# How the hand-written scheduler turns dependency tokens into semaphore waits, for all five instruction streams of the fused two-block kernel

A Trainium2 kernel in raw Bass, reviewed for correctness before it was run.

## The reference

~~~python
import math
import jax, jax.numpy as jnp
from jax import lax
import numpy as np
D_MODEL = 2048
BATCH = 1
SEQ = 256
DEPTH = 1
N_Q_HEADS = 32
N_KV_HEADS = 4
GROUP = N_Q_HEADS // N_KV_HEADS
HEAD_DIM = 64
ATTN_WIDTH = N_Q_HEADS * HEAD_DIM
KV_WIDTH = N_KV_HEADS * HEAD_DIM
WINDOW = 128
BLOCK = 128
NEG_INF = -1e30
N_BUCKETS = 32
MAX_DISTANCE = 128
LRU_WIDTH = D_MODEL
LRU_BLOCKS = 16
LRU_BLOCK_W = LRU_WIDTH // LRU_BLOCKS
CONV_WIDTH = 4
LRU_C = 8.0
D_FF = 4 * D_MODEL
EPS = 1e-6
IN_SPLITS = (LRU_WIDTH, LRU_WIDTH, ATTN_WIDTH, KV_WIDTH, KV_WIDTH, D_MODEL, D_MODEL)
IN_WIDTH = sum(IN_SPLITS)
def _rms_norm(x, g):
    xf = x.astype(jnp.float32)
    y = xf * lax.rsqrt(jnp.mean(xf * xf, axis=-1, keepdims=True) + EPS)
    return (y * g.astype(jnp.float32)).astype(x.dtype)
def _modulate(h, shift, scale):
    return h * (1.0 + scale[:, None, :]) + shift[:, None, :]
def _causal_depthwise_conv(x, w, b):
    s = x.shape[1]
    xp = jnp.pad(x, ((0, 0), (CONV_WIDTH - 1, 0), (0, 0)))
    y = b
    for k in range(CONV_WIDTH):
        y = y + xp[:, k:k + s] * w[k]
    return y
def _rg_lru(x, wa, ba, wx, bx, lam):
    b_, s, w = x.shape
    xb = x.reshape(b_, s, LRU_BLOCKS, LRU_BLOCK_W)
    r = jax.nn.sigmoid(jnp.einsum("bshi,hij->bshj", xb, wa).reshape(b_, s, w) + ba)
    i = jax.nn.sigmoid(jnp.einsum("bshi,hij->bshj", xb, wx).reshape(b_, s, w) + bx)
    log_a = -LRU_C * r.astype(jnp.float32) * jax.nn.softplus(-lam.astype(jnp.float32))
    a = jnp.exp(log_a)
    mult = jnp.sqrt(-jnp.expm1(2.0 * log_a))
    mult = jnp.where(jnp.arange(s)[None, :, None] == 0, 1.0, mult)
    u = mult * (i * x).astype(jnp.float32)
    def step(h, au):
        a_t, u_t = au
        h = a_t * h + u_t
        return h, h
    h0 = jnp.zeros((b_, w), jnp.float32)
    _, hs = lax.scan(step, h0, (jnp.swapaxes(a, 0, 1), jnp.swapaxes(u, 0, 1)))
    return jnp.swapaxes(hs, 0, 1).astype(x.dtype)
def _t5_causal_bucket(rel):
    max_exact = N_BUCKETS // 2
    relf = jnp.maximum(rel, 1).astype(jnp.float32)
    large = max_exact + (jnp.log(relf / max_exact) / math.log(MAX_DISTANCE / max_exact)
                         * (N_BUCKETS - max_exact)).astype(jnp.int32)
    large = jnp.minimum(large, N_BUCKETS - 1)
    return jnp.where(rel < max_exact, rel, large)
def _band_bias_and_mask(rel_bias, n_blocks):
    qi = jnp.arange(BLOCK)[:, None]
    ki = jnp.arange(2 * BLOCK)[None, :]
    rel = qi + BLOCK - ki
    bucket = _t5_causal_bucket(jnp.maximum(rel, 0))
    bias = jnp.transpose(rel_bias[bucket], (2, 0, 1)).astype(jnp.float32)
    bias = bias.reshape(N_KV_HEADS, GROUP, BLOCK, 2 * BLOCK)
    kpos = jnp.arange(n_blocks)[:, None, None] * BLOCK - BLOCK + ki[None]
    valid = (kpos >= 0) & (rel[None] >= 0) & (rel[None] < WINDOW)
    return bias, valid
def _swa_sink_attention(q, k, v, sinks, rel_bias):
    b_, s, _ = q.shape
    n = s // BLOCK
    bias, valid = _band_bias_and_mask(rel_bias, n)
    q = q.reshape(b_, n, BLOCK, N_KV_HEADS, GROUP, HEAD_DIM)
    def band(t):
        t = t.reshape(b_, s, N_KV_HEADS, HEAD_DIM)
        tp = jnp.pad(t, ((0, 0), (BLOCK, 0), (0, 0), (0, 0)))
        tp = tp.reshape(b_, n + 1, BLOCK, N_KV_HEADS, HEAD_DIM)
        return jnp.concatenate([tp[:, :-1], tp[:, 1:]], axis=2)
    kb, vb = band(k), band(v)
    logits = jnp.einsum("bnqkgd,bnskd->bnkgqs", q, kb,
                        preferred_element_type=jnp.float32) * (HEAD_DIM ** -0.5)
    logits = jnp.where(valid[None, :, None, None], logits + bias[None, None], NEG_INF)
    sink = sinks.astype(jnp.float32).reshape(N_KV_HEADS, GROUP)[None, None, :, :, None, None]
    m = jnp.maximum(jnp.max(logits, axis=-1, keepdims=True), sink)
    e = jnp.exp(logits - m)
    p = e / (jnp.sum(e, axis=-1, keepdims=True) + jnp.exp(sink - m))
    o = jnp.einsum("bnkgqs,bnskd->bnqkgd", p.astype(vb.dtype), vb)
    return o.reshape(b_, s, ATTN_WIDTH)
def first_inputs(seed: int = 0) -> dict:
    key = jax.random.key(seed)
    ks = jax.random.split(key, 24)
    f32 = jnp.float32
    L, D = DEPTH, D_MODEL
    def nrm(k, shape, scale):
        return jax.random.normal(k, shape, f32) * scale
    a_c = jax.random.uniform(ks[12], (L, LRU_WIDTH), f32, 0.9, 0.999)
    a0 = a_c ** (1.0 / LRU_C)
    lam = jnp.log(a0) - jnp.log1p(-a0)
    return {
        "x": nrm(ks[0], (BATCH, SEQ, D), 1.0),
        "c": nrm(ks[1], (BATCH, D), 1.0),
        "w_ada": nrm(ks[2], (L, D, 6 * D), 0.5 * D ** -0.5),
        "b_ada": nrm(ks[3], (L, 6 * D), 0.02),
        "norm1_g": 1.0 + nrm(ks[4], (L, D), 0.02),
        "w_in": nrm(ks[5], (L, D, IN_WIDTH), D ** -0.5),
        "conv_w": nrm(ks[6], (L, CONV_WIDTH, LRU_WIDTH), CONV_WIDTH ** -0.5),
        "conv_b": nrm(ks[7], (L, LRU_WIDTH), 0.02),
        "lru_wa": nrm(ks[8], (L, LRU_BLOCKS, LRU_BLOCK_W, LRU_BLOCK_W), LRU_BLOCK_W ** -0.5),
        "lru_ba": nrm(ks[9], (L, LRU_WIDTH), 0.02),
        "lru_wx": nrm(ks[10], (L, LRU_BLOCKS, LRU_BLOCK_W, LRU_BLOCK_W), LRU_BLOCK_W ** -0.5),
        "lru_bx": nrm(ks[11], (L, LRU_WIDTH), 0.02),
        "lru_lambda": lam,
        "w_lru_out": nrm(ks[13], (L, LRU_WIDTH, D), LRU_WIDTH ** -0.5),
        "w_attn_out": nrm(ks[14], (L, ATTN_WIDTH, D), ATTN_WIDTH ** -0.5),
        "attn_sinks": nrm(ks[15], (L, N_Q_HEADS), 1.0),
        "rel_bias": nrm(ks[16], (N_BUCKETS, N_Q_HEADS), 0.5),
        "w_out": nrm(ks[17], (L, D, D), D ** -0.5),
        "norm2_g": 1.0 + nrm(ks[18], (L, D), 0.02),
        "w_ff1": nrm(ks[19], (L, D, D_FF), D ** -0.5),
        "w_ff2": nrm(ks[20], (L, D_FF, D), D_FF ** -0.5),
        "final_g": 1.0 + nrm(ks[21], (D,), 0.02),
    }
def first_block(x, c, w_ada, b_ada, norm1_g, w_in, conv_w, conv_b, lru_wa, lru_ba, lru_wx,
              lru_bx, lru_lambda, w_lru_out, w_attn_out, attn_sinks, rel_bias, w_out,
              norm2_g, w_ff1, w_ff2, final_g):
    split_idx = list(np.cumsum(IN_SPLITS)[:-1])
    c_act = jax.nn.silu(c)
    for l in range(DEPTH):
        mod = jnp.dot(c_act, w_ada[l]) + b_ada[l]
        shift1, scale1, gate1, shift2, scale2, gate2 = jnp.split(mod, 6, axis=-1)
        h = _modulate(_rms_norm(x, norm1_g[l]), shift1, scale1)
        proj = jnp.einsum("bsd,de->bse", h, w_in[l])
        lru_x, lru_gate, q, k, v, g_a, g_b = jnp.split(proj, split_idx, axis=-1)
        xc = _causal_depthwise_conv(lru_x, conv_w[l], conv_b[l])
        rec = _rg_lru(xc, lru_wa[l], lru_ba[l], lru_wx[l], lru_bx[l], lru_lambda[l])
        y_a = jnp.einsum("bsw,wd->bsd", rec * jax.nn.gelu(lru_gate, approximate=True),
                         w_lru_out[l])
        att = _swa_sink_attention(q, k, v, attn_sinks[l], rel_bias)
        y_b = jnp.einsum("bsw,wd->bsd", att, w_attn_out[l])
        merged = jax.nn.sigmoid(g_a) * y_a + jax.nn.sigmoid(g_b) * y_b
        x = x + gate1[:, None, :] * jnp.einsum("bsd,de->bse", merged, w_out[l])
        h2 = _modulate(_rms_norm(x, norm2_g[l]), shift2, scale2)
        ff = jnp.square(jax.nn.relu(jnp.einsum("bsd,df->bsf", h2, w_ff1[l])))
        x = x + gate2[:, None, :] * jnp.einsum("bsf,fd->bsd", ff, w_ff2[l])
    return _rms_norm(x, final_g)
DEPTH_2 = 2
HEAD_DIM_2 = 128
H_FOX = 6
H_DSA = 6
H_MEM = 4
D_FOX = H_FOX * HEAD_DIM_2
D_DSA = H_DSA * HEAD_DIM_2
D_MEMG = H_MEM * HEAD_DIM_2
D_MIX = D_FOX + D_DSA + D_MEMG
IDX_HEADS = 16
IDX_DIM = 64
INDEX_TOPK = 256
N_MEM = 256
Q_BLOCK = 128
ROPE_THETA = 10000.0
LN_EPS = 1e-5
ALPHA = (2 * DEPTH_2) ** 0.25
BETA = (8 * DEPTH_2) ** -0.25
NEG = -1e30
SPLITS = (
    D_FOX, D_FOX, D_FOX, D_FOX, H_FOX,
    D_DSA, D_DSA, D_DSA, D_DSA,
    IDX_HEADS * IDX_DIM, IDX_DIM, IDX_HEADS,
    D_MEMG, D_MEMG,
)
N_IN = sum(SPLITS)
def rope(x, pos):
    d = x.shape[-1]
    half = d // 2
    inv_freq = ROPE_THETA ** (-jnp.arange(half, dtype=jnp.float32) / half)
    ang = pos.astype(jnp.float32)[:, None] * inv_freq[None, :]
    cos = jnp.cos(ang)[None, :, None, :].astype(x.dtype)
    sin = jnp.sin(ang)[None, :, None, :].astype(x.dtype)
    x1, x2 = x[..., :half], x[..., half:]
    return jnp.concatenate([x1 * cos - x2 * sin, x2 * cos + x1 * sin], axis=-1)
def to_blocks(a):
    b, s = a.shape[0], a.shape[1]
    return jnp.moveaxis(a.reshape(b, s // Q_BLOCK, Q_BLOCK, *a.shape[2:]), 1, 0)
def from_blocks(a):
    a = jnp.moveaxis(a, 0, 1)
    return a.reshape(a.shape[0], a.shape[1] * a.shape[2], *a.shape[3:])
def fox_attention(q, k, v, cum_logf):
    b, s, h, d = q.shape
    scale = d ** -0.5
    key_pos = jnp.arange(s)
    c_keys = jnp.transpose(cum_logf, (0, 2, 1))
    q_pos = key_pos.reshape(s // Q_BLOCK, Q_BLOCK)
    def one_block(args):
        qb, cb, tb = args
        sc = jnp.einsum('bqhd,bkhd->bhqk', qb, k).astype(jnp.float32) * scale
        sc = sc + (jnp.transpose(cb, (0, 2, 1))[:, :, :, None] - c_keys[:, :, None, :])
        causal = tb[:, None] >= key_pos[None, :]
        sc = jnp.where(causal[None, None], sc, NEG)
        p = jax.nn.softmax(sc, axis=-1).astype(v.dtype)
        return jnp.einsum('bhqk,bkhd->bqhd', p, v)
    out = lax.map(one_block, (to_blocks(q), to_blocks(cum_logf), q_pos))
    return from_blocks(out)
def dsa_attention(q, k, v, q_idx, k_idx, w_idx):
    b, s, h, d = q.shape
    topk = min(INDEX_TOPK, s // 4)
    scale = d ** -0.5
    idx_scale = IDX_DIM ** -0.5
    key_pos = jnp.arange(s)
    q_pos = key_pos.reshape(s // Q_BLOCK, Q_BLOCK)
    def one_block(args):
        qb, qib, wb, tb = args
        rel = jax.nn.relu(jnp.einsum('bqhi,bki->bqhk', qib, k_idx).astype(jnp.float32) * idx_scale)
        score = jnp.einsum('bqhk,bqh->bqk', rel, wb.astype(jnp.float32))
        causal = tb[:, None] >= key_pos[None, :]
        score = jnp.where(causal[None], score, NEG)
        _, sel = lax.top_k(score, topk)
        valid = sel <= tb[None, :, None]
        kg = jax.vmap(lambda kk, ii: kk[ii])(k, sel)
        vg = jax.vmap(lambda vv, ii: vv[ii])(v, sel)
        sc = jnp.einsum('bqhd,bqkhd->bhqk', qb, kg).astype(jnp.float32) * scale
        sc = jnp.where(jnp.transpose(valid, (0, 1, 2))[:, None], sc, NEG)
        p = jax.nn.softmax(sc, axis=-1).astype(vg.dtype)
        return jnp.einsum('bhqk,bqkhd->bqhd', p, vg)
    out = lax.map(one_block, (to_blocks(q), to_blocks(q_idx), to_blocks(w_idx), q_pos))
    return from_blocks(out)
def memory_attention(q, k_mem, v_mem):
    scale = q.shape[-1] ** -0.5
    sc = jnp.einsum('bshd,bmhd->bhsm', q, k_mem).astype(jnp.float32) * scale
    p = jax.nn.softmax(sc, axis=-1).astype(v_mem.dtype)
    return jnp.einsum('bhsm,bmhd->bshd', p, v_mem)
def layer_norm(z, g, b):
    zf = z.astype(jnp.float32)
    mu = jnp.mean(zf, axis=-1, keepdims=True)
    var = jnp.mean(jnp.square(zf - mu), axis=-1, keepdims=True)
    out = (zf - mu) * lax.rsqrt(var + LN_EPS) * g.astype(jnp.float32) + b.astype(jnp.float32)
    return out.astype(z.dtype)
def hybrid_layer(x, mem, w_in, b_forget, w_mem_kv, w_out, ln_gain, ln_bias):
    b, s, _ = x.shape
    pos = jnp.arange(s)
    h = jnp.einsum('bsd,dn->bsn', x, w_in)
    offsets = np.cumsum(SPLITS)[:-1].tolist()
    (fq, fk, fv, fg, f_logit,
     dq, dk, dv, dg,
     iq, ik, iw,
     mq, mg) = jnp.split(h, offsets, axis=-1)
    heads = lambda t, nh: t.reshape(b, s, nh, HEAD_DIM_2)
    log_f = jax.nn.log_sigmoid(f_logit.astype(jnp.float32) + b_forget.astype(jnp.float32))
    cum_logf = jnp.cumsum(log_f, axis=1)
    y_fox = fox_attention(heads(fq, H_FOX), heads(fk, H_FOX), heads(fv, H_FOX), cum_logf)
    y_fox = y_fox.reshape(b, s, D_FOX) * jax.nn.silu(fg)
    q_idx = rope(iq.reshape(b, s, IDX_HEADS, IDX_DIM), pos)
    k_idx = rope(ik.reshape(b, s, 1, IDX_DIM), pos)[:, :, 0, :]
    w_idx = iw * (IDX_HEADS ** -0.5)
    y_dsa = dsa_attention(rope(heads(dq, H_DSA), pos), rope(heads(dk, H_DSA), pos), heads(dv, H_DSA),
                          q_idx, k_idx, w_idx)
    y_dsa = y_dsa.reshape(b, s, D_DSA) * jax.nn.silu(dg)
    kv = jnp.einsum('bmd,dn->bmn', mem, w_mem_kv)
    k_mem, v_mem = jnp.split(kv, 2, axis=-1)
    m = mem.shape[1]
    y_mem = memory_attention(heads(mq, H_MEM), k_mem.reshape(b, m, H_MEM, HEAD_DIM_2),
                             v_mem.reshape(b, m, H_MEM, HEAD_DIM_2))
    y_mem = y_mem.reshape(b, s, D_MEMG) * jax.nn.silu(mg)
    y = jnp.concatenate([y_fox, y_dsa, y_mem], axis=-1)
    y = jnp.einsum('bsn,nd->bsd', y, w_out)
    return layer_norm(ALPHA * x + y, ln_gain, ln_bias)
def second_inputs(seed: int = 0) -> dict:
    key = jax.random.key(seed)
    ks = jax.random.split(key, 8)
    x = jax.random.normal(ks[0], (BATCH, SEQ, D_MODEL), jnp.float32)
    mem = jax.random.normal(ks[1], (BATCH, N_MEM, D_MODEL), jnp.float32)
    w_in = jax.random.normal(ks[2], (DEPTH_2, D_MODEL, N_IN), jnp.float32) * D_MODEL ** -0.5
    b_forget = 3.0 + 0.5 * jax.random.normal(ks[3], (DEPTH_2, H_FOX), jnp.float32)
    w_mem_kv = jax.random.normal(ks[4], (DEPTH_2, D_MODEL, 2 * D_MEMG), jnp.float32) * D_MODEL ** -0.5
    w_out = jax.random.normal(ks[5], (DEPTH_2, D_MIX, D_MODEL), jnp.float32) * (D_MIX ** -0.5) * BETA
    ln_gain = 1.0 + 0.05 * jax.random.normal(ks[6], (DEPTH_2, D_MODEL), jnp.float32)
    ln_bias = 0.02 * jax.random.normal(ks[7], (DEPTH_2, D_MODEL), jnp.float32)
    return {"x": x, "mem": mem, "w_in": w_in, "b_forget": b_forget, "w_mem_kv": w_mem_kv,
            "w_out": w_out, "ln_gain": ln_gain, "ln_bias": ln_bias}
def second_block(x, mem, w_in, b_forget, w_mem_kv, w_out, ln_gain, ln_bias):
    h = x
    for l in range(DEPTH_2):
        h = hybrid_layer(h, mem, w_in[l], b_forget[l], w_mem_kv[l], w_out[l], ln_gain[l], ln_bias[l])
    return h
def setup_inputs(seed=0):
    out = dict(first_inputs(seed))
    for name, value in second_inputs(seed + 1).items():
        if name != "x":
            out[name + "_2"] = value
    return out
def reference(
    x, c, w_ada, b_ada, norm1_g, w_in, conv_w, conv_b, lru_wa, lru_ba, lru_wx, lru_bx,
    lru_lambda, w_lru_out, w_attn_out, attn_sinks, rel_bias, w_out, norm2_g, w_ff1, w_ff2,
    final_g, mem_2, w_in_2, b_forget_2, w_mem_kv_2, w_out_2, ln_gain_2, ln_bias_2,
):
    x = first_block(
        x, c, w_ada, b_ada, norm1_g, w_in, conv_w, conv_b, lru_wa, lru_ba, lru_wx, lru_bx,
        lru_lambda, w_lru_out, w_attn_out, attn_sinks, rel_bias, w_out, norm2_g, w_ff1, w_ff2,
        final_g,
    )
    return second_block(
        x, mem_2, w_in_2, b_forget_2, w_mem_kv_2, w_out_2, ln_gain_2, ln_bias_2,
    )
_drawn_inputs = setup_inputs
def setup_inputs(seed=0):
    import zlib
    import numpy as np
    out = dict(_drawn_inputs(seed))
    spreads = {}
    factors = {'norm1_g': 8.0,
     'conv_b': 5.41,
     'lru_wa': 2.68,
     'lru_ba': 8.0,
     'lru_bx': 8.0,
     'attn_sinks': 8.0,
     'rel_bias': 3.42,
     'norm2_g': 5.761,
     'final_g': 2.689,
     'mem_2': 3.666,
     'b_forget_2': 40.752,
     'w_mem_kv_2': 3.523}
    for name, (base, spread) in spreads.items():
        noise = np.random.default_rng([zlib.crc32(name.encode()), seed]).standard_normal(out[name].shape)
        drawn = base * np.exp(spread * noise) if base else spread * noise
        out[name] = __import__('jax').numpy.asarray(drawn.astype(out[name].dtype))
    for name, factor in factors.items():
        out[name] = (out[name] * factor).astype(out[name].dtype)
    return out
~~~

## The kernel before

This version passed the check below.

Parts that the change does not touch are left out, as marked.

~~~python
from collections import deque
from contextlib import ExitStack
import numpy as np
import concourse.bass as bass
from concourse import mybir
F32 = mybir.dt.float32
F32R = mybir.dt.float32r
ALU = mybir.AluOpType
ACT = mybir.ActivationFunctionType
AX = mybir.AxisListType
D = 2048
S = 256
NB = D // 128
EPS = 1e-6
LN_EPS = 1e-5
ALPHA = 4 ** 0.25
NEG = -1e30
TAKEN = -3e38
SC1 = 64 ** -0.5
SC2 = 128 ** -0.5
V_N1, V_CW, V_CB, V_BA, V_BX, V_LAM, V_N2, V_FG = 0, 16, 80, 96, 112, 128, 144, 160
V_LNG, V_LNB, V_C, V_ADA, V_SINK, V_BF = 176, 208, 240, 256, 352, 384
V_END = 396
C_ONE, C_ID, C_DUP, C_SWAP, C_U = 0, 128, 256, 384, 512
C_COS128, C_SIN128, C_COS64, C_SIN64, C_END = 768, 1024, 1280, 1536, 1792
CH = 1024
NRAW = 5
NSP = 4
AHEAD = NSP - 1
def build(nc, d_x, d_mem, d_vec, d_cst, d_hot, d_relb, d_ada, d_lru, d_w, d_s2, d_out):
    ctx = ExitStack()
    with ctx:
        cur = [16512]
        def place(nbytes):
            at = cur[0]
            cur[0] += nbytes
            return at
        def at(name, shape, off, dt=F32):
            return nc.alloc_sbuf_tensor_at(name, shape, dt, offset=off)
        o_raw = place(NRAW * CH * 4)
        o_hi = place(NSP * CH * 4)
        o_lo = place(NSP * CH * 4)
        raw = [at(f"raw{i}", [128, CH], o_raw + i * CH * 4) for i in range(NRAW)]
        whi = at("whi", [128, NSP, CH], o_hi, F32R)
        wlo = at("wlo", [128, NSP, CH], o_lo, F32R)
        RES = at("RES", [128, NB, S], place(NB * S * 4))
        o_h = place(2 * NB * S * 4)
        Hhi = at("Hhi", [128, NB, S], o_h, F32R)
        Hlo = at("Hlo", [128, NB, S], o_h + 16384, F32R)
        o_a = place(4 * 16384)
        o_acc = place(4096)
        o_kv = place(8192)
        KM = at("KM", [128, 4, S], o_kv)
        VM = at("VM", [128, 2, 512], o_kv + 4096)
        o_cst = place(C_END * 4)
        cst = at("cst", [128, C_END], o_cst)
        raw.append(at("raw5", [128, CH], o_cst + C_DUP * 4))
        raw.extend(at(f"raw{6 + i}", [128, CH], o_a + 49152 + i * 4096) for i in range(4))
        vec = at("vec", [128, V_END], place(1600))
        mod = at("mod", [128, 96], place(384))
        A1v = at("A1v", [128, NB], place(64))
        A2v = at("A2v", [128, NB], place(64))
        o_lp = place(3 * 2048)
        o_pt = place(2 * 2048)
        o_bt = place(2 * 2048)
        o_tg = place(4 * 2048)
        o_sm = place(384)
        assert cur[0] <= 229344, cur[0]
        LP = at("LP", [128, 3, 2, S], o_lp)
        PT = at("PT", [128, 2, 4, 128], o_pt)
        BT = at("BT", [128, 2, 2, S], o_bt)
        TG = at("TG", [128, 4, 512], o_tg)
        SM = at("SM", [128, 4, 6, 2], o_sm)
        MX8 = at("MX8", [128, 2, 8], o_sm + 192)
        ones = cst[:, C_ONE:C_ONE + 128]
        ident = cst[:, C_ID:C_ID + 128]
        U = cst[:, C_U:C_U + 256]
        acc = [at("acc0", [128, CH], o_acc), at("acc1", [128, CH], o_a)]
        AT = at("AT", [128, NB, S], o_a)
        XC = at("XC", [128, NB, S], o_a + 16384)
        AA = at("AA", [128, NB, S], o_a + 32768)
        MM = at("MM", [128, NB, S], o_a + 49152)
        Zh = at("Zh", [128, NB, S], o_a + 16384, F32R)
        Zl = at("Zl", [128, NB, S], o_a + 32768, F32R)
        KT = at("KT", [128, 2, S], o_kv)
        VT = at("VT", [128, 2, 256], o_kv + 2048)
        Mh0 = at("Mh0", [128, NB, S], o_a + 16384, F32R)
        Ml0 = at("Ml0", [128, NB, S], o_a + 49152, F32R)
        Fh = [at(f"Fh{i}", [128, 8, S], o_a + 32768 * i, F32R) for i in range(2)]
        Fl = [at(f"Fl{i}", [128, 8, S], o_a + 32768 * i + 8192, F32R) for i in range(2)]
        DQ = at("DQ", [128, 6, S], o_a)
        DK = at("DK", [128, 6, S], o_a + 6144)
        DV = at("DV", [128, 2, 768], o_a + 12288)
        FQ = at("FQ", [128, 6, S], o_a + 18432)
        FK = at("FK", [128, 6, S], o_a + 24576)
        FV = at("FV", [128, 2, 768], o_a + 30720)
        MQ = at("MQ", [128, 4, S], o_a + 36864)
        IQ = at("IQ", [128, 8, S], o_a + 40960)
        Y = at("Y", [128, NB, S], o_a + 49152)
        Yh = at("Yh", [128, NB, S], o_a + 49152, F32R)
        Yl = at("Yl", [128, NB, S], o_a, F32R)
        Mh1 = at("Mh1", [128, NB, S], o_a + 16384, F32R)
        Ml1 = at("Ml1", [128, NB, S], o_a + 32768, F32R)
        IK = at("IK", [128, S], o_acc)
        SC = at("SC", [128, 384], o_acc + 1024)
        TK = at("TK", [128, 2, 22], o_acc + 2560)
        LF = at("LF", [128, 2, 6], o_acc + 2752)
        CQ = at("CQ", [128, 2, 6], o_acc + 2816)
        SMALL = at("SMALL", [128, 6, 16], o_acc + 2880)
        hot = at("hot", [32, 384], o_kv)
        relb = at("relb", [32, 32], o_kv + 1536)
        gsb = at("gsb", [32, 384], o_kv + 2048)
        LPS = at("LPS", [128, 8, 16], o_lp)
        CS = at("CS", [128, NB], o_sm + 256)
        SPH = at("SPH", [128, NB], o_sm + 320)
        bank = [nc.alloc_psum_tensor(f"bank{i}", [128, 512], F32) for i in range(3)]
        pS2 = nc.alloc_psum_tensor("pS2", [128, 2, 512], F32)
        pS = pS2[:, 0, :]
        pT, pO, pM = (nc.alloc_psum_tensor(f"p{i}", [128, 512], F32) for i in "TOM")
        gdram = nc.dram_tensor("gtab", (32, 384), F32, kind="Internal").ap()
        prog = {e: [] for e in ("pe", "act", "dve", "pool", "sp")}
        sems = {e: ctx.enter_context(nc.semaphore(f"s_{e}")) for e in ("pe", "act", "dve", "pool")}
        names = {id(s): e for e, s in sems.items()}
        count = {}
        reached = {}
        def dma_sem(name):
            return ctx.enter_context(nc.semaphore(name))
        def signal(sem, by):
            count[id(sem)] = count.get(id(sem), 0) + by
            return sem, count[id(sem)]
        def wait(e, toks):
            for sem, v in toks:
                if reached.get((e, id(sem)), 0) < v:
                    reached[(e, id(sem))] = v
                    prog[e].append(lambda eng, sem=sem, v=v: eng.wait_ge(sem, v))
        def op(e, fn, *toks):
            wait(e, toks)
            sem = sems[e]
            tok = signal(sem, 1)
            prog[e].append(lambda eng: fn(eng).then_inc(sem, 1))
            if e == "pe":
                st["pe"] = tok
            return tok
        def quiet(e, fn, *toks):
            wait(e, toks)
            prog[e].append(fn)
        def dma(e, out, in_, sem, *toks):
            wait(e, toks)
            tok = signal(sem, 16)
            prog[e].append(lambda eng: eng.dma_start(out, in_).then_inc(sem, 16))
            return tok
        def tt(e, out, a, b, o, *toks):
            return op(e, lambda g: g.tensor_tensor(out, a, b, o), *toks)
        def ts(e, out, a, s1, o1, s2, o2, *toks):
            if o2 is None:
                return op(e, lambda g: g.tensor_scalar(out, a, s1, None, o1), *toks)
            return op(e, lambda g: g.tensor_scalar(out, a, s1, s2, o1, o2), *toks)
        def stt(out, a, s, b, o0, o1, *toks):
            return op("dve", lambda g: g.scalar_tensor_tensor(out=out, in0=a, scalar=s, in1=b, op0=o0, op1=o1), *toks)
        def act(out, in_, f, *toks, **kw):
            return op("act", lambda g: g.activation(out, in_, f, **kw), *toks)
        def over(ap, n):
            a = list(ap.ap)
            return bass.AP(tensor=ap.tensor, offset=ap.offset, ap=[list(a[0]), [0, n]] + [list(z) for z in a[1:]])
        def spread(ap, n):
            return bass.AP(tensor=ap.tensor, offset=ap.offset, ap=[list(ap.ap[0]), [0, n]])
        def mirrored(ap):
            a = [list(z) for z in ap.ap]
            step, n = a[-1]
            return bass.AP(tensor=ap.tensor, offset=ap.offset + step * (n - 1), ap=a[:-1] + [[-step, n]])
        def v32(ap):
            return ap.bitcast(F32)
        stream = []
        s_raw = [dma_sem(f"s_raw{i}") for i in range(10)]
        raw_free = [[] for _ in range(10)]
        slot_of = []
        before = []
        sp_free = [[] for _ in range(NSP)]
        landed = {}
        st = {"dma": 0, "split": 0, "w": 0, "main": 0, "tick": 0, "pe": None, "span": 2, "open": 0, "lag": False}
        ready = {}
        acc_free = [[], []]
        modtok = {}
        released = set()
        def pump():
            while st["dma"] < len(stream) and (before[st["dma"]] is None or before[st["dma"]] in released):
                i = st["dma"]
                r = slot_of[i]
                n = stream[i]["n"]
                landed[i] = dma("sp", raw[r][:, 0:n], stream[i]["src"], s_raw[r], *raw_free[r])
                st["dma"] += 1
        def release(i, toks):
            raw_free[slot_of[i]] = toks
            released.add(i)
            pump()
        lagging = []
        def low_half():
            while lagging:
                lagging.pop(0)()
        def push_split():
            i = st["split"]
            el = stream[i]
            r = slot_of[i]
            while i not in landed:
                low_half()
            kind = el["kind"]
            if kind == "w":
                s = el["slot"]
                n = el["n"]
                th = act(whi[:, s, 0:n], raw[r][:, 0:n], ACT.Copy, landed[i], *sp_free[s])
                low_half()
                wt = list(sp_free[s])
                def low(i=i, s=s, n=n, r=r, th=th, wt=wt):
                    tl = tt("dve", wlo[:, s, 0:n], raw[r][:, 0:n], v32(whi[:, s, 0:n]), ALU.subtract, landed[i], th, *wt)
                    ready[i] = [th, tl]
                    release(i, [th, tl])
                lagging.append(low)
                if not st["lag"]:
                    low_half()
            elif kind == "ada":
                g, kt = el["g"], el["kt"]
                k = g // 2 if g in (0, 2) else (g - 1) // 2 if g < 4 else 0
                ac = acc[k]
                cs = CS[:, kt:kt + 1]
                if kt == 0:
                    assert g < 4 or g == 4 or g - 1 in modtok
                    t = ts("dve", ac[:, :], raw[r][:, :], cs, ALU.mult, None, None, landed[i], t_cs, *acc_free[k])
                elif g >= 4 and kt % 2:
                    t = act(raw[r][:, :], raw[r][:, :], ACT.Copy, landed[i], t_cs, scale=cs)
                    t = tt("pool", ac[:, :], ac[:, :], raw[r][:, :], ALU.add, t, ada_last[0])
                else:
                    t = stt(ac[:, :], raw[r][:, :], cs, ac[:, :], ALU.mult, ALU.add, landed[i], ada_last[0])
                ada_last[0] = t
                release(i, [t])
                if kt == NB - 1:
                    def fold(g=g, t=t, k=k, ac=ac):
                        for j in range(8):
                            o, w = pM[:, j:j + 1], ac[:, j * 128:(j + 1) * 128]
                            f = lambda e, o=o, w=w: e.matmul(o, w, ones[:, 0:1], start=True, stop=True)
                            if j < 7:
                                quiet("pe", f, t, t_cst, *free["M"])
                            else:
                                tp = op("pe", f, t)
                        tm = tt("dve", mod[:, 8 * g:8 * g + 8], pM[:, 0:8], vec[:, V_ADA + 8 * g:V_ADA + 8 * g + 8],
                                ALU.add, tp, t_vec)
                        free["M"] = [tm]
                        acc_free[k] = [tp]
                        modtok[g] = tm
                    if g in (2, 0):
                        fold()
                    elif g < 4:
                        folds.append(fold)
                    else:
                        defer(4, fold)
            elif kind == "mem":
                low_half()
                q = el["q"]
                mh, ml = el["dst"]
                src = raw[r][:, :].rearrange("p (b s) -> p b s", b=4)
                wt = el["after"]()
                th = act(mh[:, 4 * q:4 * q + 4, :], src, ACT.Copy, landed[i], *wt)
                tl = tt("dve", ml[:, 4 * q:4 * q + 4, :], src, v32(mh[:, 4 * q:4 * q + 4, :]), ALU.subtract, landed[i], th, *wt)
                release(i, [th, tl])
                el["done"][q] = [th, tl]
            st["split"] += 1
        def ensure(i):
            while st["split"] <= i and st["split"] < len(stream):
                push_split()
        jobs = deque()
        flight = []
        later = []
        subs = []
        def rest_of(r):
            for n, fn in enumerate(f for f in r or () if f):
                subs.append((st["tick"] + 1 + n, fn))
        def run_subs(upto=None):
            while subs and (upto is None or min(x[0] for x in subs) <= upto):
                x = min(subs, key=lambda x: x[0])
                subs.remove(x)
                x[1]()
        def advance():
            run_subs()
            for j in list(flight):
                rest_of(j["steps"][j["at"]]())
                j["at"] += 1
                if j["at"] == len(j["steps"]):
                    flight.remove(j)
            if jobs:
                j = {"steps": jobs.popleft(), "at": 0}
                rest_of(j["steps"][0]())
                j["at"] = 1
                if j["at"] < len(j["steps"]):
                    flight.append(j)
        def tick():
            st["tick"] += 1
            due = [x for x in later if x[0] <= st["tick"]]
            for x in due:
                later.remove(x)
                x[1]()
            run_subs(st["tick"])
            if st["tick"] % st["span"] == 0:
                advance()
        def flush_later():
            while later:
                later.sort(key=lambda x: x[0])
                later.pop(0)[1]()
        def drain_jobs():
            while jobs or flight or subs:
                advance()
        def defer(n, fn):
            later.append((st["tick"] + n, fn))
        free = {k: [] for k in ("S", "T", "O", "M", "TG0", "TG1", "TG2", "TG3", "BT0", "BT1", "PT0", "PT1",
                                "LP0", "LP1", "LP2", "SM0", "SM1", "SM2", "SM3")}
        main_free = [[] for _ in range(3)]
        steps = []
        def unit(src, u, nkc, xact, evac, mode="f", kt0=0, width=256, kc0=0, corder=(0, 1, 2, 3), part=None, hold=None):
            steps.append(("unit", dict(src=src, u=u, nkc=nkc, x=xact, evac=evac, mode=mode, kt0=kt0, width=width, kc0=kc0,
                                   corder=corder, part=part, hold=hold)))
        def call(fn):
            steps.append(("call", fn))
        def run_unit(s):
            x = s["x"]()
            if s["part"] == "close":
                ps, b = s["hold"]["ps"], s["hold"]["bank"]
            elif s["part"] == "open" and st["main"] > 2:
                b = "SSOT"[st["open"]]
                ps = (pS, pS2[:, 1, :], pO, pT)[st["open"]]
                wait("pe", free[b])
                st["open"] += 1
            else:
                b = st["main"] % 3
                st["main"] += 1
# ... lines 333 to 339 left out
            for c in range(s["nkc"]):
                i = s["ids"][c]
                el = stream[i]
                ensure(s["ahead"][c])
                if i not in ready:
                    low_half()
                wait("pe", ready[i])
# ... lines 347 to 458 left out
        def total(bk, key, acc_, src, t_src, mark):
            for n, (x, t) in enumerate(((acc_, st[key]), (src, t_src))):
                for h in range(2):
                    tp = op("pe", lambda e, x=x, h=h, n=n: e.matmul(
                        bk[:, 0:256], ones, x[:, h * 256:(h + 1) * 256], start=(n == 0 and h == 0), stop=(n == 1 and h == 1),
                        skip_group_check=True), t, t_cst, *free["S" if bk is pS else "T"])
            st[mark] = tp
        def square_up(j, tok):
# ... lines 467 to 512 left out
        def emit_h(b, kind, tr, g, sh, last_read, tmod=()):
# ... lines 514 to 524 left out
            sl, key = tslot(b)
            w = tfree.get(key, free["TG2"] + free["TG3"])
            t = stt(sl, r, g, Rv, ALU.mult, ALU.mult, tr, t_vec, *tmod, *w, *restok[b])
            tx = []
# ... lines 529 to 540 left out
        PERM = []
# ... lines 542 to 544 left out
        XR = at("XR", [128, NB, S], o_a + 32768)
# ... lines 546 to 556 left out
        def norm1(half):
# ... lines 558 to 560 left out
            for b in range(c0, c0 + 8):
                restok[b] = [t_x]
                sl, key = tslot(b)
                w = tfree.get(key, free["TG2"] + free["TG3"])
                g, sh, hi, lo = A1v[:, b:b + 1], mod[:, b:b + 1], Hhi[:, b, :], Hlo[:, b, :]
                th = act(hi, XR[:, b, :], ACT.Identity, xrtok[b // 2], tm, modtok[half], scale=g, bias=sh)
# ... lines 567 to 624 left out
        LW = [at(f"LW{c}", [128, CH], o_lp + 4096 * c if c < 3 else o_kv + 4096) for c in range(4)]
# ... lines 626 to 718 left out
        def attn_steps(heads, nk, scale, bias, out, sink=None, pre=None, outtok=None, d64=False):
# ... lines 720 to 722 left out
            L = LP[:, n % 3, :, 0:nk]
# ... lines 724 to 728 left out
            def s0():
                bi, bt = (None, []) if bias is None else bias()
                for i, (q, k, _, tk) in enumerate(heads()):
                    fn = lambda e, q=q, k=k, i=i: e.matmul(pS2[:, i, 0:nk], q, k, start=True, stop=True,
                                                           skip_group_check=True)
                    tp = op("pe", fn, *tk, *free["S"])
                def logits():
                    sv = pS2[:, :, 0:nk]
                    if bi is None:
                        t = ts("dve", L, sv, scale, ALU.mult, None, None, tp, *free[lp])
                    else:
# ... lines 740 to 742 left out
                    if pre:
                        pre(t)
                    if sink is None:
                        t = op("dve", lambda e: e.tensor_reduce(nm, L, AX.X, ALU.max, negate=True), t, *free[sm])
                    else:
# ... lines 748 to 752 left out
                def exps():
                    t = s["nm"]
                    for i in range(2):
                        te = op("act", lambda e, i=i: e.activation(L[:, i, :], L[:, i, :], ACT.Exp, bias=nm[:, i:i + 1],
                                                                   accum_out=rs[:, i:i + 1]), t)
                    if sink is not None:
                        te = act(es, es, ACT.Exp, s["es"])
                    s["e"] = te
                return [logits, exps] if st["span"] > 2 else [lambda: (logits(), exps())]
            def s1():
                t = s["e"]
                if sink is not None:
                    t = tt("dve", rs, rs, es, ALU.add, t)
                t = op("dve", lambda e: e.reciprocal(rd, rs), t)
# ... lines 767 to 786 left out
            def s3():
# ... lines 788 to 795 left out
                src = mirrored(pO[:, 0:128]) if d64 else pO[:, 0:256].rearrange("p (a q) -> p a q", a=2)
                t = act(out, src, ACT.Copy, tp, *(s.get("war", [])))
                free["O"] = [t]
                outtok(t)
# ... lines 800 to 889 left out
        TB = at("TB", [128, NB, S], o_a + 16384)
# ... lines 891 to 1046 left out
        def layer(l):
# ... lines 1048 to 1140 left out
            def idx_steps(t, b):
# ... lines 1142 to 1144 left out
                L = LP[:, n % 3, :, 0:nk]
# ... lines 1146 to 1157 left out
                def s1():
                    ta = x_["a"]
                    for i in range(2):
                        w = TK[:, t, 2 * b + i:2 * b + i + 1]
                        if b == 0 and i == 0:
                            ta = ts("dve", sc_t[t], L[:, 0, :], w, ALU.mult, None, None, ta, s_["w"],
                                    *st.get("sc_read", []))
                        else:
                            ta = stt(sc_t[t], L[:, i, :], w, sc_t[t], ALU.mult, ALU.add, ta, x_["a"], *sctok[t])
# ... lines 1167 to 1447 left out
        for i in range(len(stream)):
# ... lines 1449 to 1451 left out
            slot_of.append(r)
            before.append(owner.get(r))
            owner[r] = i
        pos = {i: n for n, i in enumerate(order)}
# ... lines 1456 to 1509 left out
def kernel(**inp):
# ... lines 1511 to 1549 left out
    for name, z in o.items():
        arrays[f"in_{name}"] = z
        ap[name] = nc.dram_tensor(f"in_{name}", z.shape, _mybir.dt.from_np(z.dtype), kind="ExternalInput").ap()
    out = nc.dram_tensor("out_0", (128, NB, S), F32, kind="ExternalOutput").ap()
# ... lines 1554 to 1560 left out
~~~

## The change

The kernel records, for each instruction, the tokens of the instructions it depends on, and `wait` turns them into `wait_ge` calls. The change emits waits only for tokens from another engine or from a DMA, and treats each engine's in-order stream as the ordering for its own results. This removes many waits from the VectorE, ScalarE and GpSimd programs and shortens chains of small dependent operations. Increments, token numbering, DMA semaphores and waits between engines stay as they were.

~~~diff
--- before.py
+++ after.py
@@ -128,8 +128,9 @@
         def signal(sem, by):
             count[id(sem)] = count.get(id(sem), 0) + by
             return sem, count[id(sem)]
         def wait(e, toks):
+            toks = [z for z in toks if z[0] is not sems.get(e)]
             for sem, v in toks:
                 if reached.get((e, id(sem)), 0) < v:
                     reached[(e, id(sem))] = v
                     prog[e].append(lambda eng, sem=sem, v=v: eng.wait_ge(sem, v))
~~~

## The check

The check is the build for the chip, then a run in the instruction-level simulator with its race detector on. The run must end, and the outputs must be finite and agree with the reference within bounds. The ways it can end:

A. it passes
B. a data race: two accesses to the same memory (SBUF, PSUM or DRAM) that nothing orders, a PSUM bank conflict among them
C. a semaphore race: a wait that different increments can meet, or an increment or clear that is not ordered with a wait and can change what the wait sees
D. deadlock or hang: instructions wait on each other for ever, whether the build finds the cycle, the simulator stops, or the run times out
E. NaN or inf turns up in an output or on the way
F. wrong values: finite, but they differ from the reference by more than the check allows
G. a read of memory that was never written or still holds another tile's data, or an access out of bounds
H. the build refuses the kernel: no space, an operand or instruction that the hardware rules do not allow, or a check of the builder such as low-precision accumulation
I. the chip stops the program with an error

## The review, before the run

**What the new line does.** `toks = [z for z in toks if z[0] is not sems.get(e)]` drops every token whose semaphore belongs to the waiting engine. `sems` has pe, act, dve and pool. For "sp", `sems.get(e)` is None and nothing is dropped. DMA tokens use their own semaphores and survive. The filter serves `op`, `quiet`, `dma` and the direct `wait("pe", ...)` calls, so it is global.

**Semaphore counts.** `signal` still adds 1 per `op` and 16 per DMA, and each `op` still does `.then_inc(sem, 1)`. Only waits disappear, so no wait can become unreachable and no new cycle can form. `reached` is keyed by engine and semaphore, so dropped entries do not suppress waits on other semaphores. Deadlock and build faults look closed.

**Cross-engine hand-offs.** The weight split keeps `th` (ACT) before the DVE subtract, and `ready[i]` before the matmuls. `raw_free` still gates the SP DMA. The ada groups with `g >= 4` alternate DVE and Pool on `ac`, and `ada_last[0]` then names the other engine, so that chain remains ordered.

**TensorE.** The engine reads SBUF and writes only PSUM. Accumulating matmuls in `total` had no wait on each other before, and that version passed. Matmuls complete in program order, so losing PE's own waits is low risk, except between matmuls of different row tiles that write one PSUM bank.

**VectorE read-after-write.** This is where the removed waits carried the order.

- Ada groups with `g < 4`: `kt == 0` writes all 1024 columns of `ac` with `ts("dve", ac[:, :], ...)`. The next trip runs `stt(raw[r][:, :], cs, ac[:, :], ..., landed[i], ada_last[0])`, which reads and rewrites the same 4 KiB per partition. `ada_last[0]` is a DVE token, so only `landed[i]` remains. That DMA fills a different raw slot and, at the start, is not issued after the previous DVE op, so it orders nothing about `ac`. With `NB = 16` there are 15 such links per group.
- Attention `logits`: `ts("dve", L, sv, ...)` is followed by `tensor_reduce(nm, L, ..., negate=True)` with `t, *free[sm]`. Here `t` is the DVE token, so nothing visible orders the write of `L` before its read.
- `s1`: with a sink, `tt("dve", rs, rs, es, ...)` writes `rs`, and `reciprocal(rd, rs)` then waits only on that DVE token. These are tiny operands, back to back.
- `idx_steps`: `stt(sc_t[t], L[:, i, :], w, sc_t[t], ...)` reads the sum that the previous DVE op wrote. `ta` is dropped and `x_["a"]` was already needed by the first link, so it does not order the second after it.

**Does the stream itself order these?** Program order fixes issue, not visibility of the earlier write. The Trainium skill's "VectorE: DVE Perf Modes" says the pipeline drain is no data fence: on trn2 a dependent Vector op with no semaphore was measured reading a stale per-partition statistic and a stale tail of the preceding tile. It says ScalarE's accumulator output, used as the next op's scale, is stale in the same way. A detector that models engine completion separately from issue must report these pairs. A detector that treats one engine as sequential would let them pass, and this is the main uncertainty.

**GpSimd.** The skill's "GPSIMD Engine Reference" says consecutive Pool instructions do not synchronise the eight cores. The visible Pool adds work partition by partition and alternate with DVE, so they are less exposed.

**Indices, shapes, numerics.** No operand, layout, address, dtype or formula changes. If the simulator applies each engine's ops in order, the values are those of the passing version. Uninitialised reads and NaN are therefore unlikely as the first report.

**Least trusted place.** The in-place `ac` accumulation in the `"ada"` branch for `g < 4`: its only link between successive DVE ops was `ada_last[0]`. The `ts`/`tensor_reduce` pair on `L` is next.

Chances: A 17%, B 76%, C 2%, D 1%, E 1%, F 1%, G 1%, H 0.5%, I 0.5%.

Forecast: B

## The result

The version failed with a data race.

~~~text
RaceCondition: Single-core race (core 0)
READ(LPS_115) without proper synchronization with prior op WRITE(LPS_115) which is DVE instruction #1, but this READ is only synchronized with DVE instructions through #0.
Prior Instruction I-28032 : DVE TensorScalarPtr wait:S[s_act]>=1 out=[dt.float32@LPS_115_set+16:[[128, 128], [1, 16]]] in=[dt.float32@LPS_115_set:[[128, 128], [1, 16]], 1, dt.float32@vec_67_set+240:[[396, 128], [1, 16]]] op0=AluOpType.add reverse0=False op1=AluOpType.mult reverse1=False apply_transpose=False is_tensor_scalar_addr=False is_scalar_tensor_tensor=True is_tensor_tensor_scan=False negate_second_output=False  update:S[s_dve]++1
Current Instruction I-28033 : DVE TensorScalarPtr out=[dt.float32@CS_116_set:[[16, 128], [1, 16]]] in=[dt.float32@LPS_115_set+16:[[128, 128], [1, 16]], 0.5] op0=AluOpType.mult reverse0=False op1=AluOpType.bypass reverse1=False apply_transpose=False is_tensor_scalar_addr=False is_scalar_tensor_tensor=False is_tensor_tensor_scan=False negate_second_output=False  update:S[s_dve]++1
~~~

## Why

The fault is the one added line, `toks = [z for z in toks if z[0] is not sems.get(e)]`. For `e == "dve"` it removes every token whose semaphore is `s_dve`. Those were the tokens that made a Vector instruction wait for an earlier Vector instruction whose result it reads.

The tool names the pair. The prior instruction is a DVE scalar-tensor-tensor with `wait:S[s_act]>=1`. It reads `LPS_115_set`, adds 1, multiplies by `vec` at element 240, and writes 16 elements per partition at `LPS_115_set+16`. The offsets fit the code: `LPS` is `[128, 8, 16]`, so its row is 128 elements and offset 16 is `LPS[:, 1, :]`. `V_C` is 240, and `CS` has `NB` = 16 columns. The code that issues the pair is among the lines left out.

The current instruction reads that same `LPS_115_set+16`, multiplies by 0.5 and writes `CS_116_set`. It carries no wait field, while the prior one still has its ACT wait. That is the filter's signature: the token from another engine survived and the engine's own did not.

Order of events as the checker sees it:

- The write is DVE instruction #1, and its completion is announced by `update:S[s_dve]++1`.
- Nothing makes the read wait for that increment, so the read is "only synchronized with DVE instructions through #0".
- 1 is greater than 0, so the read of the written bytes is a race. Being next in the DVE stream does not count as completion.

The earlier version passed the same check. The shown difference is the filter, so the dropped wait is what made this pair safe. Increments, addresses and arithmetic are unchanged and have nothing to do with it. Nor does the `None` case for "sp", where the filter drops nothing.

The same line strips other visible links:

- the `"ada"` chain on `ac` for `g < 4`, through `ada_last[0]`;
- `ts("dve", L, sv, ...)` followed by `tensor_reduce(nm, L, ...)`;
- `tt("dve", rs, rs, es, ...)` followed by `reciprocal(rd, rs)`;
- the `sc_t[t]` accumulation in `idx_steps`.

By its name, `t_cs` in the ada branch is the token of the `CS` write. That write is on DVE, so the first DVE use of `cs` would lose its wait too. The run stopped at the first pair, so none of these was reported.

No repair is shown. The smallest supported one is to delete the added line, which gives back the version that passed. It is a cure: it restores every wait that the filter dropped. Repairing only the `LPS`/`CS` pair should merely move the report to a later pair (not run).

Limiting the filter to `e == "pe"` is a narrower variant, also not run. The accumulating matmuls in `total` carry no wait on each other and passed. That does not cover every PE token in the lines left out.

The evidence does not settle which ACT and Pool waits could safely go, or whether any dropped wait was redundant.

## On a chip

Harm is likely: the Trainium skill's "VectorE: DVE Perf Modes" reports trn2 measurements in which a Vector instruction with no semaphore read stale data that the Vector instruction just before it had written, and says the pipeline drain is no fence. Here `CS` could be built from old `LPS` bytes and pass wrong scales to the modulation sums without any error. This exact pair was not measured on a chip.

## The review in hindsight

The forecast was right and the cause was right. The deciding step was "Program order fixes issue, not visibility of the earlier write", joined to the observation that the filter removes every DVE token from a DVE wait. Closing semaphore counts and cross-engine hand-offs first left same-engine pairs, read-after-write among them, as the exposed class.

The review put its least trust in the `ac` accumulation for `g < 4`. The tool stopped earlier, at the pair that builds `CS`, whose code is among the lines left out, so that is no fault of the review. The visible branch did offer one more link that the review did not list: `t_cs` in `ts("dve", ac[:, :], raw[r][:, :], cs, ...)`, a possible same-engine token guarding a `[P, 1]` scalar. Its engine could not be read from the printed code.

The doubt left open, whether the detector treats one engine as sequential, is now answered for DVE: it does not.

## What to carry to other kernels

When a change removes waits because "one engine runs in order", check each same-engine read-after-write: issue order does not show that the earlier write has landed. On VectorE check that each dependent instruction is ordered after its producer's completion, by the producer's semaphore, through another engine that waited on it, or by an explicit drain; here the race detector reported a pair in one DVE stream that lacked this. A filter in a shared wait helper can affect any such pair, so review it engine by engine and dependency by dependency.
